# A change to a kernel

A Trainium2 kernel in Tile. Each change is traced through the code before it is run; then its result is given, and at the end why.

## The inputs

From the reference program:

~~~python
D_MODEL = 1024
BATCH = 1
SEQ = 512
DEPTH = 2
N_META = 16
Q_BLOCK = 128
GROUP_HEAD_DIM = 64
D_MIX = D_MODEL
ATTN_HEADS = 8
ATTN_HEAD_DIM = 64
D_ATTN = ATTN_HEADS * ATTN_HEAD_DIM
D_CONV = D_MIX // 4
D_SC = D_MIX - D_ATTN - D_CONV
CONV_KERNEL = 31
SC_KERNEL = 3
D_FF = 2816
FFN_KERNEL = 3
RMS_EPS = 1e-6
LN_EPS = 1e-5
IN_SPLITS = (D_ATTN, D_ATTN, D_ATTN, ATTN_HEADS,
             D_CONV, D_CONV,
             D_SC, D_SC, D_SC)
D_IN = sum(IN_SPLITS)
NEG_INF = -1e30
kernel_name = "hymba_style_fox_conformer_shortconv_hybrid"
_drawn_inputs = setup_inputs
def setup_inputs(seed: int = 0) -> dict:
    key = jax.random.key(seed)
    ks = jax.random.split(key, 20)
    f32 = jnp.float32
    def nrm(k, shape, scale):
        return jax.random.normal(k, shape, f32) * scale
    def gain(k, shape):
        return 1.0 + 0.05 * jax.random.normal(k, shape, f32)
    x = jax.random.normal(ks[0], (BATCH, SEQ, D_MODEL), f32)
    meta_tokens = nrm(ks[1], (N_META, D_MODEL), 1.0)
    col_scale = np.ones((D_IN,), np.float32)
    f0 = 3 * D_ATTN
    col_scale[f0:f0 + ATTN_HEADS] = 0.1
    w_in = nrm(ks[2], (DEPTH, D_MODEL, D_IN), D_MODEL ** -0.5) * jnp.asarray(col_scale)
    b_forget = jax.random.uniform(ks[3], (DEPTH, ATTN_HEADS), f32, 3.0, 6.0)
    return {
        "x": x,
        "meta_tokens": meta_tokens,
        "mix_pre_g": gain(ks[4], (DEPTH, D_MODEL)),
        "mix_post_g": gain(ks[5], (DEPTH, D_MODEL)),
        "w_in": w_in,
        "b_forget": b_forget,
        "a_dw_w": nrm(ks[6], (DEPTH, CONV_KERNEL, D_CONV), CONV_KERNEL ** -0.5),
        "a_dw_b": nrm(ks[7], (DEPTH, D_CONV), 0.02),
        "a_ln_g": gain(ks[8], (DEPTH, D_CONV)),
        "a_ln_b": nrm(ks[9], (DEPTH, D_CONV), 0.02),
        "a_pw_w": nrm(ks[10], (DEPTH, D_CONV, D_CONV), D_CONV ** -0.5),
        "sc_conv_w": nrm(ks[11], (DEPTH, SC_KERNEL, D_SC), SC_KERNEL ** -0.5),
        "head_g": gain(ks[12], (DEPTH, D_MIX)),
        "w_out": nrm(ks[13], (DEPTH, D_MIX, D_MODEL), D_MIX ** -0.5),
        "ffn_pre_g": gain(ks[14], (DEPTH, D_MODEL)),
        "ffn_post_g": gain(ks[15], (DEPTH, D_MODEL)),
        "ffn_w_up": nrm(ks[16], (DEPTH, D_MODEL, 2 * D_FF), D_MODEL ** -0.5),
        "ffn_conv_w": nrm(ks[17], (DEPTH, FFN_KERNEL, 2 * D_FF), FFN_KERNEL ** -0.5),
        "ffn_w_down": nrm(ks[18], (DEPTH, D_FF, D_MODEL), D_FF ** -0.5),
    }
def setup_inputs(seed=0):
    import zlib
    import numpy as np
    out = dict(_drawn_inputs(seed))
    spreads = {}
    factors = {'a_ln_b': 4.381}
    for name, (base, spread) in spreads.items():
        noise = np.random.default_rng([zlib.crc32(name.encode()), seed]).standard_normal(out[name].shape)
        drawn = base * np.exp(spread * noise) if base else spread * noise
        out[name] = __import__('jax').numpy.asarray(drawn.astype(out[name].dtype))
    for name, factor in factors.items():
        out[name] = (out[name] * factor).astype(out[name].dtype)
    return out
~~~

## The kernel

This version passes the check below. Parts that the changes do not touch are left out, as marked.

~~~python
from collections import deque
from contextlib import ExitStack
import concourse.bass as bass
import concourse.tile as tile
from concourse import mybir
from concourse._compat import with_exitstack
from concourse.masks import make_identity, make_upper_triangular
F32 = mybir.dt.float32
F32R = mybir.dt.float32r
BF16 = mybir.dt.bfloat16
AF = mybir.ActivationFunctionType
ALU = mybir.AluOpType
P = 128
D = 1024
KD = D // P
L = 528
N_META = 16
H = L // 2
# ... lines 19 to 21 left out
CK = 31
# ... lines 23 to 88 left out
def wide_ids(chunks):
    out = set(range(1, FIRST["ffn_w_down"]))
    for i, c in enumerate(chunks):
        if c[0] == "w_out" or (c[0] == "ffn_w_down" and c[2] + c[3] == NF):
# ... lines 93 to 95 left out
            if m == KD - 1:
                out.update(range(i + 2, i + 1 + FIRST[c[0]]))
# ... lines 98 to 103 left out
    def __init__(self, time=None):
        self.time = time
# ... lines 106 to 115 left out
        if self.open or any(u.time is None for u in self.users):
            return None
        return max((u.time for u in self.users), default=0.0)
class Ring:
    def __init__(self, bufs, taken=()):
        bufs = range(bufs) if isinstance(bufs, int) else bufs
        self.slots = deque(Slot() for _ in range(len(bufs) - len(taken)))
# ... lines 123 to 127 left out
        slot.buf = self.slots.popleft().buf
        self.slots.append(slot)
class When:
    def __init__(self, get):
        self.get = get
    @property
    def time(self):
        toks = self.get()
        return None if toks is None else Flow.ready(toks)
# ... lines 137 to 148 left out
class Flow:
# ... lines 150 to 159 left out
    def op(self, eng, us, fn, after=(), prio=1, lat=0.0, takes=()):
        tok = Tok()
        self.n += 1
        waits = list(after) + [Head(r) for r, _ in takes]
        self.pend.setdefault(eng, []).append((prio, self.n, us, fn, waits, tok, lat, self.now, takes))
        self.free.setdefault(eng, 0.0)
        return tok
    def mm(self, us):
        self.pe += us
        return Tok(self.pe + 0.17)
    def thread(self, gen, first=False):
        self.threads.insert(0 if first else len(self.threads), [gen, [Tok(self.pe)]])
    def grab(self, ring, slot=None):
# ... lines 173 to 189 left out
        return all(t[0] in self.lasting for t in self.threads) and all(o[0] >= 2 for ops in self.pend.values() for o in ops)
    def run(self, stop=None):
        while True:
# ... lines 193 to 216 left out
            if eng is not None:
                self.pend[eng].remove(o)
                _, _, us, fn, _, tok, lat, _, takes = o
# ... lines 220 to 222 left out
                self.free[eng] = start + us
                tok.time = start + us + lat
# ... lines 225 to 245 left out
def tile_hybrid_trunk(ctx: ExitStack, tc: tile.TileContext, xT, wflat, pv_d, out):
# ... lines 247 to 249 left out
    def T(pool, shape, dt, tag, bufs=None):
        uid[0] += 1
        kw = {} if bufs is None else {"bufs": bufs}
        return pool.tile(list(shape), dt, tag=tag, name=f"{tag}_{uid[0]}", **kw)
    const = ctx.enter_context(tc.tile_pool(name="const", bufs=1))
    keep = ctx.enter_context(tc.tile_pool(name="keep", bufs=1))
    wp = ctx.enter_context(tc.tile_pool(name="wp", bufs=3))
# ... lines 257 to 305 left out
    flow = Flow()
# ... lines 307 to 309 left out
    def half_sl(hf):
        return slice(H * hf, H * (hf + 1))
    def load_h(pool, src, prio=0):
        t = T(pool, [P, KD, L], F32, "h", 1)
        at = {(hf, k0): flow.op("sp", dma_us(2 * H), lambda k0=k0, hf=hf: nc.sync.dma_start(
            t[:, k0:k0 + 2, half_sl(hf)], src[:, k0:k0 + 2, half_sl(hf)]), prio=prio + 3 * hf, lat=dma_lat(2 * H))
# ... lines 316 to 337 left out
        return T(wx[0], [P, WCHUNK], F32R, tag) if i in wide else T(wp, [P, CHUNK], F32R, tag)
    def prep_one():
# ... lines 340 to 345 left out
        raw = T(wp, [P, CHUNK], F32, "raw", 3)
        nc.sync.dma_start(raw[:, :sz], wflat[offs[i]:offs[i] + P * sz].rearrange("(p s) -> p s", p=P))
        hi, lo = wtile(i, "whi"), wtile(i, "wlo")
        nc.scalar.copy(hi[:, :sz], raw[:, :sz])
# ... lines 350 to 358 left out
    def split_ahead():
# ... lines 360 to 363 left out
        raw = T(wp, [P, CHUNK], F32, "raw", 3)[:, :z - a]
        nc.sync.dma_start(raw, wflat[offs[i]:offs[i] + P * sz].rearrange("(p s) -> p s", p=P)[:, a:z])
        hi, lo = (T(wx[0], [P, WCHUNK], F32R, tag)[:, :z - a] for tag in ("whi", "wlo"))
        nc.scalar.copy(hi, raw)
# ... lines 368 to 381 left out
    def act(us, fn, *after, **kw):
        return flow.op("act", us, fn, after, **kw)
    def dve(us, fn, *after, **kw):
        return flow.op("dve", us, fn, after, **kw)
    def gp(us, fn, *after, **kw):
        return flow.op("pool", us, fn, after, **kw)
    def dma(out, in_, *after, **kw):
        return flow.op("sp", 0.35, lambda: nc.sync.dma_start(out, in_), after, **kw)
    class Early:
# ... lines 391 to 394 left out
        def begin(self, hf, i, *after):
# ... lines 396 to 398 left out
            flow.thread(self.steps(hf, i, after))
            flow.lasting.append(flow.threads[-1][0])
        def steps(self, hf, i, after):
            a, z = self.spans[hf]
            halves = (hf,) if a >= H * hf and z <= H * (hf + 1) else (0, 1)
            there = {k: When(lambda k=k: [t for h in halves for t in self.y_at[k, h]]
# ... lines 405 to 430 left out
        flow.now = flow.pe = max([flow.now, flow.pe] + list(flow.free.values()))
# ... lines 432 to 447 left out
    def plan_block(i, prio):
# ... lines 449 to 452 left out
        slot = Slot()
# ... lines 454 to 463 left out
        def high():
            box["hi"] = wtile(i, "whi")
            nc.scalar.copy(box["hi"][:, :sz], box["raw"][:, :sz])
        def low():
            lo = wtile(i, "wlo")
            nc.vector.tensor_sub(lo[:, :sz], box["raw"][:, :sz], box["hi"][:, :sz].bitcast(F32))
# ... lines 470 to 481 left out
        got = flow.op(queue, dma_us(sz), load, behind if queue == "wdma" else (), prio=prio, lat=dma_lat(sz), takes=[(raws, slot)])
        if queue == "sp":
            behind[:] = [got]
        a = act(act_us(sz), high, got, *fetched, prio=prio, takes=[(ring, b.slot)])
        filled[:] = [a]
        b.tok = dve(dve_us(sz), low, a, prio=prio)
# ... lines 488 to 509 left out
    class First:
# ... lines 511 to 514 left out
        def alone(self, hf, both, *ids):
            slots = [(yield from flow.grab(pring[0]["mm" if both else "s"], self.slot[hf, ids[0]]))]
            t = mmt(slots[0].buf) if both else psum[:, slots[0].buf]
            for j, i in enumerate(ids):
                self.ps[hf, i] = t[:, j, :self.n[hf]] if both else t[:, :self.n[hf]]
                yield [self.ws[i].tok]
                for k in range(KD):
                    yield [When(lambda: self.at.get((hf, k)))]
# ... lines 523 to 525 left out
        def steps(self, hf, *group):
# ... lines 527 to 538 left out
            for k in range(KD):
                yield [When(lambda: self.at.get((hf, k - k % 2)))]
# ... lines 541 to 548 left out
    class Norms:
# ... lines 550 to 559 left out
        def square(self, key, k, src, n, *after, prio=1):
            apart = self.alone.get(key, self.apart.get(key[0], 0))
            s = self.sums.setdefault(key, {"parts": {}})
            us = act_us(2 * n)
# ... lines 564 to 567 left out
            if k == 0:
                a = act(us, lambda: squares(lambda: T(self.pool, [P, 2, H], F32, "acc", 2)[:, :, :n]), *after,
                        prio=prio, takes=[(self.acc, slot)])
                s["acc"], s["at"] = box, a
            else:
                a = act(us, lambda: squares(lambda: self.c_tile(n)), *after, prio=prio, takes=[(self.c, slot)])
                if k < KD - 2 * apart:
                    s["at"] = dve(dve_us(2 * n), lambda: nc.vector.tensor_add(s["acc"]["c"], s["acc"]["c"], box["c"]),
                                  a, s["at"], prio=prio)
# ... lines 577 to 584 left out
            box, slot = {"tiles": (0,)}, Slot()
# ... lines 586 to 591 left out
        def factor(self, key, n, out=None):
# ... lines 593 to 597 left out
            for j in range(n_parts):
                yield [When(lambda: there(j))]
# ... lines 600 to 604 left out
                tiles = box.get("tiles", (0, 1))
# ... lines 606 to 611 left out
            us, vs = act_us(n), dve_us(n)
# ... lines 613 to 616 left out
            a = act(us, ln, tok, prio=-1, takes=[(self.rs, mine)])
            b = act(us, lambda: nc.scalar.activation(s["t"], s["t"], AF.Exp, scale=-0.5), a, prio=-1)
            c = act(us, lambda: nc.scalar.activation(s["r"], s["t"], AF.Square), b, prio=-1)
# ... lines 620 to 632 left out
    def pre_norm(norms, key, hg, hg_at, a, z, at, hf, prio):
# ... lines 634 to 636 left out
        def pair(k, prio):
# ... lines 638 to 641 left out
            c = act(act_us(2 * n), lambda: nc.scalar.copy(hi, y), f, prio=prio)
# ... lines 643 to 646 left out
    def post_norm(norms, key, nkey, h, h_at, a, z, yp, g, g_next, at, hf, prio, out_at, y_out, on_pe=()):
# ... lines 648 to 693 left out
        for k in on_pe:
# ... lines 695 to 698 left out
            out_at[hf, k] = act(act_us(2 * n), lambda k=k, t=t: nc.scalar.copy(h[:, k:k + 2, a:z], t),
# ... lines 700 to 704 left out
    class Front:
        def __init__(self, pool, first):
            self.pool, self.first, self.at = pool, first, {}
            self.conv, self.apads, self.sigs = [], [], []
            for j in range(2):
                self.sigs.append(T(pool, [P, L], F32, ("sccx", "cxp")[j]))
                apad = T(pool, [P, L + CK - 1], F32, "apad", 2)
                nc.gpsimd.memset(apad[:, :CK - 1], 0.0)
                self.apads.append(apad)
                self.conv.append(T(pool, [P, L], F32, "cacc", 2))
        def gated(self, hf, j, tok, rz=None, rz_at=None):
            first, us = self.first, act_us(H)
            sig = self.sigs[j][:, half_sl(hf)]
            gate, got = first.ps[hf, 2 * j], first.ps[hf, 2 * j + 1]
# ... lines 719 to 722 left out
            b = act(us, lambda: nc.scalar.activation(sig, src, AF.Exp, scale=-1.0), b)
            a = b if rz is None else a
            b = act(us, lambda: nc.scalar.activation(sig, sig, AF.Ln, bias=c_one), b)
            b = act(us, lambda: nc.scalar.activation(sig, sig, AF.Exp, scale=-1.0), b)
            if rz is not None:
                b = dve(dve_us(H), lambda: nc.vector.tensor_mul(sig, sig, rz), b, prio=0)
            self.at[hf, j] = d = dve(dve_us(H), lambda: nc.vector.tensor_mul(
                self.apads[j][:, CK - 1 + H * hf:CK - 1 + H * (hf + 1)], got, sig), b, prio=0)
            for i in range(2):
                first.slot[hf, 2 * j + i].close(a, d)
    def mixer(l, ypool, first, close_first, spans, front, rz0_at):
# ... lines 734 to 739 left out
        if not begun_front:
            front = Front(ms.enter_context(tc.tile_pool(name=f"mq{l}", bufs=1, reuse_waits="tile")), first)
        mq = front.pool
        mp = ms.enter_context(tc.tile_pool(name=f"mp{l}", bufs=1, reuse_waits="tile"))
# ... lines 744 to 746 left out
        conv, apads, gated_at, gated = front.conv, front.apads, front.at, front.gated
        def tap(j, i):
            src = apads[j][:, i:i + L]
            if i == 0:
                nc.vector.tensor_scalar(conv[j], in0=src, scalar1=col("a_dw_w", CK * j),
                                        scalar2=col("a_dw_b", j), op0=ALU.mult, op1=ALU.add)
            else:
                nc.vector.scalar_tensor_tensor(conv[j], in0=src, in1=conv[j], scalar=col("a_dw_w", CK * j + i),
                                               op0=ALU.mult, op1=ALU.add)
        taps = []
        def conv_taps():
            last = [gated_at[1, j] for j in range(2)]
            for i in range(CK):
                for j in range(2):
                    last[j] = dve(stt_us(L), lambda j=j, i=i: tap(j, i), last[j], prio=4 if i < CK - LATE else 0.5)
            taps.extend(last)
        def renorm(k):
            c = half_sl(0)
# ... lines 765 to 773 left out
            a = act(act_us(2 * H), lambda: nc.scalar.copy(hi, box["t"]), d, prio=1)
# ... lines 775 to 792 left out
        flow.thread(firsts())
        flow.run(lambda: not flow.threads)
        sc, sc_at = {}, {}
        def sc_c(j):
            t = sc[j] = T(mq, [P, L], F32, "sccx")
            def use(hf, ps, tok, rz=None):
                c = half_sl(hf)
# ... lines 800 to 802 left out
                    return [e]
                sc_at[j, "c", hf] = act(act_us(H), lambda: nc.scalar.copy(t[:, c], ps), tok)
                return [sc_at[j, "c", hf]]
            return use
        def sc_x(j):
            t = sc[j]
            cx = T(mq, [P, L + 2], F32, "cxp")
            nc.gpsimd.memset(cx[:, :2], 0.0)
            got = []
            def shift(i):
                if i == 2:
                    nc.vector.tensor_scalar(t, in0=cx[:, 2:], scalar1=col("sc_w", 3 * j + 2), scalar2=None, op0=ALU.mult)
                else:
                    nc.vector.scalar_tensor_tensor(t, in0=cx[:, i:i + L], scalar=col("sc_w", 3 * j + i), in1=t,
                                                   op0=ALU.mult, op1=ALU.add)
            def use(hf, ps, tok, rz=None):
                c = half_sl(hf)
                got.append(dve(dve_us(H), lambda: nc.vector.tensor_mul(cx[:, 2 + H * hf:2 + H * (hf + 1)], ps, t[:, c]),
                               tok, sc_at[j, "c", hf], prio=0))
                if hf:
                    d = got
                    for i in (2, 0, 1):
                        d = [dve(stt_us(L), lambda i=i: shift(i), *d, prio=3)]
                    sc_at[j, "x"] = d[0]
                return [got[-1]]
            return use
        def sc_b(j):
            t = sc[j]
            def use(hf, ps, tok):
                c = half_sl(hf)
                d = dve(dve_us(H), lambda: nc.vector.tensor_mul(t[:, c], ps, t[:, c]), tok, sc_at[j, "x"], prio=0)
                sc_at[j, "b", hf] = d
                if hf:
                    flow.thread(sc_norm(j), True)
                return [d]
            return use
        evacs = []
        for i, make in ((4, sc_c), (5, sc_x)):
            use = make(0)
            for hf in range(2):
                evacs += use(hf, first.ps[hf, i], first.tok[hf, 5], rz0 if hf == 0 else None)
        flow.run(lambda: all(t.time is not None for t in evacs + renormed + list(gated_at.values())))
        close_first()
        ap = ms.enter_context(tc.tile_pool(name=f"ap{l}", bufs=1, side="right", reuse_waits="tile"))
        banks = {"mm": Ring((0, 1)), "s1": Ring((3, 4)), "st": Ring((5, 6)), "acc": Ring((2, 7))}
        rings = {"p": Ring(NPT), "rs": Ring(2)}
        def bank(kind):
            slot = yield from flow.grab(banks[kind])
            return psum[:, slot.buf], slot
        def proj(use):
            blk = yield from flow_w()
            w = blk.w
            for hf in range(2):
                d, slot = yield from bank("mm")
                d = d[:, :H]
                for k in range(KD):
                    mm3({hf: d}, w, [k], u_rhs, start=k == 0, stop=k == KD - 1)
                    tok = flow.mm(3 * mm_us(H))
                    if k < KD - 1:
                        yield
                if hf:
                    blk.slot.close(tok)
                slot.close(*use(hf, d, tok))
                yield
        def ytiles(i):
            return (T(ypool, [P, L], F32R, f"yhi{i}"), T(ypool, [P, L], F32R, f"ylo{i}"))
        def rsq(x, slot, eps, tok, prio=1):
            mine = Slot()
            box = {}
            us = act_us(H)
            def ln():
                box["r"], box["t"] = (T(mp, [P, H], F32, f"rs_{i}", 2) for i in "rt")
                nc.scalar.activation(box["r"], x, AF.Ln, bias=c_eps[eps] if eps else 0.0)
            a = act(us, ln, tok, prio=prio, takes=[(rings["rs"], mine)])
            b = act(us, lambda: nc.scalar.activation(box["r"], box["r"], AF.Exp, scale=-0.5), a, prio=prio)
            c = act(us, lambda: nc.scalar.activation(box["t"], box["r"], AF.Square), b, prio=prio)
            d = dve(dve_us(H), lambda: nc.vector.scalar_tensor_tensor(
                box["t"], in0=x, scalar=eps, in1=box["t"], op0=ALU.add, op1=ALU.mult), c, prio=prio)
            slot.close(a, d)
            e = dve(dve_us(H), lambda: nc.vector.scalar_tensor_tensor(
                box["t"], in0=box["t"], scalar=3.0, in1=box["r"], op0=ALU.subtract, op1=ALU.mult), d, prio=prio)
            return box, mine, e
        def head_norm(i, yt, hf, x, slot, eps, tok):
            if hf == 0:
                y[i] = ytiles(i)
            yhi, ylo = y[i]
            c = half_sl(hf)
            box, mine, e = rsq(x, slot, eps, tok)
            f = dve(stt_us(H), lambda: nc.vector.scalar_tensor_tensor(
                yt[:, c], in0=yt[:, c], scalar=gcol("head_g", i), in1=box["t"], op0=ALU.mult, op1=ALU.mult), e)
            mine.close(f)
            g = act(act_us(H), lambda: nc.scalar.copy(yhi[:, c], yt[:, c]), f)
            d = dve(dve_us(H), lambda: nc.vector.tensor_sub(ylo[:, c], yt[:, c], yhi[:, c].bitcast(F32)), g)
            y_at[i, hf] = [g, d]
            return d
        def plain_head_norm(i, yt, sq, toks, waits=()):
            sqs = [act(act_us(H), lambda hf=hf: nc.scalar.activation(sq[:, half_sl(hf)], yt[:, half_sl(hf)], AF.Square),
                       toks[hf], *waits) for hf in range(2)]
            out = []
            for hf in range(2):
                yield [sqs[hf]]
                ps, slot = yield from bank("mm")
                nc.tensor.matmul(ps[:, :H], lhsT=bd, rhs=sq[:, half_sl(hf)], start=True, stop=True)
                out.append(head_norm(i, yt, hf, ps[:, :H], slot, RMS_EPS, flow.mm(4 * mm_us(H))))
                yield
            return out
        def sc_norm(j):
            sq = T(mq, [P, L + 2], F32, "cxp")[:, :L]
            yield from plain_head_norm(6 + j, sc[j], sq, [sc_at[j, "b", hf] for hf in range(2)])
            sc_done[j] = True
        sc_done = {}
        fx = T(ap, [P, 5, HEADS], F32, "fx")
        nc.gpsimd.memset(fx, 0.0)
        vals = T(ap, [P, 5, HEADS, DH], F32, "vals")
        nc.gpsimd.memset(vals[:, 4], 0.0)
        pw_place[0] = lambda: T(ap, [P, 1024], F32R, "pw")
        gt = T(ap, [P, 5, HEADS], F32, "gt")
        causal = T(ap, [P, 400], BF16, "causal")
        nc.gpsimd.memset(causal, 0.0)
        nc.gpsimd.affine_select(out=causal[:, 400 - P:], in_=causal[:, 400 - P:], compare_op=ALU.is_ge, fill=NEG, base=0,
                                pattern=[[-1, P]], channel_multiplier=1)
        kh = [[T(ap, [P, L], F32R, f"k{i}{p}") for p in range(2)] for i in range(4)]
        qh = [[T(ap, [P, L], F32R, f"q{i}{p}") for p in range(2)] for i in range(4)]
        def rows(hd):
            main = DH * (hd % 2)
            aux = DH - main
            return slice(main, main + DH), slice(aux, aux + DH), slice(aux + 32, aux + 33)
        for i in range(4):
            _, other, mrow = rows(i)
            aux = other.start
            mset(kh[i][0][other], 0.0)
            mset(kh[i][0][mrow], 1.0)
            mset(qh[i][0][aux:aux + 32], 1.0)
            mset(qh[i][0][aux + 32:aux + 64], 0.0)
        g_hl = [T(mp, [P, L], F32, "sq", 2)[:HEADS].bitcast(F32R) for _ in range(2)]
        pts = [T(ap, [P, P0[5]], F32, f"p{i}") for i in range(NPT)]
        for t in pts:
            nc.gpsimd.memset(t[:, P0[4]:], 0.0)
        v_at = {}
        def v_proj(j):
            blks = []
            for _ in range(2):
                blks.append((yield from flow_w()))
            wv = [b.w for b in blks]
            nw = wv[0][0].shape[-1]
            fs, vs = [], []
            def out(b, n, ps, tok):
                src = ps[:n, :256].rearrange("p (h d) -> p h d", d=DH)
                c = _COLS["b_forget"]
                a = act(act_us(256), lambda: nc.scalar.copy(vals[:n, b, 4 * j:4 * j + 4], src), tok)
                vs.append(a)
                if nw == 256:
                    return [a]
                fs.append(dve(0.2, lambda: nc.vector.tensor_add(fx[:n, b, :], ps[:n, 256:nw], pv[:n, c:c + HEADS]),
                              tok, prio=0))
                return [a, fs[-1]]
            for b in range(5):
                n = min(P, L - P * b)
                ps, slot = yield from bank("mm")
                for k in range(KD):
                    w = wv[k // 4]
                    for p, (wi, ui) in enumerate(((0, 0), (0, 1), (1, 0))):
                        nc.tensor.matmul(ps[:n, :nw],
                                         lhsT=(uhi, ulo)[ui][:, k, P * b:P * b + n],
                                         rhs=w[wi][:, k % 4, :],
                                         start=k == 0 and p == 0, stop=k == KD - 1 and p == 2)
                    tok = flow.mm(3 * mm_us(nw))
# ... lines 970 to 977 left out
            if nw > 256:
                flow.thread(forget_gate(fs), True)
        def forget_gate(toks):
# ... lines 981 to 1000 left out
            for b0, b1 in ((0, 3), (3, 5)):
# ... lines 1002 to 1008 left out
                a = act(act_us(w), lambda ps=ps, c=c, w=w: nc.scalar.copy(g_hl[0][:, c], ps[:HEADS, :w]),
# ... lines 1010 to 1026 left out
        def q_proj(j):
            free = [When(lambda hd=hd: st_at.get(hd)) for hd in (2 * j - 4, 2 * j - 3)] if j > 1 else [zero]
# ... lines 1029 to 1039 left out
            def use(hf, ps, tok):
                out = []
                for hd in (2 * j, 2 * j + 1):
                    c = half_sl(hf)
# ... lines 1044 to 1054 left out
        def k_proj(j):
            def high(hd, c, ps):
                main = rows(hd)[0]
                nc.scalar.copy(kh[hd % 4][0][main, c], ps[main])
# ... lines 1059 to 1062 left out
            def use(hf, ps, tok):
                out = []
                for hd in (2 * j, 2 * j + 1):
                    c = half_sl(hf)
# ... lines 1067 to 1083 left out
        def maxima():
            for hd in range(HEADS):
                yield [When(lambda: k_at.get(hd)), When(lambda: q_at[hd] if hd // 2 in k2_at else None),
                       When(lambda: gate_at.get(hd))] + ([When(lambda: begun.get(hd - 1))] if hd else [])
# ... lines 1088 to 1168 left out
        def weighing():
            flat = slice(N_META, L)
            for pr in range(HEADS // 2):
                pair = (2 * pr, 2 * pr + 1)
                yield [When(lambda: v_at.get(pr // 2))] + [When(lambda hd=hd: p_at.get((hd, "all"))) for hd in pair]
# ... lines 1174 to 1179 left out
                us = 0.18
                for b in range(5):
                    s0 = max(N_META, P * b)
                    val = lambda hd, b=b: vals[:, b, hd, :]
                    if b == 0:
                        both(z[:, :N_META], val, lambda hd: p_box[hd][:, :N_META], True, True)
                        us += 0.22
                    both(x[:, s0 - N_META:L - N_META], val,
                         lambda hd, b=b, s0=s0: p_box[hd][:, P0[b] + s0 - P * b:P0[b + 1]], b == 0, b == 4)
                    us += max(0.22, 4 * mm_us(L - s0))
# ... lines 1190 to 1194 left out
                us += 0.44 + 4 * mm_us(P - N_META) + 4 * mm_us(L - P)
                tok = flow.mm(us)
# ... lines 1197 to 1199 left out
                yt, sq = T(mp, [P, L], F32, "yta", 2), T(mp, [P, L], F32, "sq", 2)
                s2 = T(mp, [P, L], F32, "s2", 1)
                zq = T(mp, [P, 2 * N_META], F32, "zq", 2)
                waits = norm_at.get(pr - 2, [zero])
                w = L - N_META
                a = act(act_us(w), lambda: nc.scalar.activation(s2[:, flat], y[:, :w], AF.Square), tok, *s2_at, prio=0)
                c = act(act_us(w), lambda: nc.scalar.activation(sq[:, flat], x[:, :w], AF.Square), tok, *waits, prio=0)
                g = act(act_us(2 * N_META), lambda: nc.scalar.activation(zq, z[:, :2 * N_META], AF.Square), tok, prio=0)
                h0 = act(act_us(N_META), lambda: nc.scalar.copy(yt[:, :N_META], z[:, :N_META]), tok, *waits)
                h1 = act(act_us(w), lambda: nc.scalar.copy(yt[:, flat], x[:, :w]), tok, *waits)
                d0 = dve(0.19, lambda: nc.vector.tensor_add(sq[:, :N_META], zq[:, :N_META], zq[:, N_META:]), g, *waits, prio=0)
                d1 = dve(dve_us(w), lambda: nc.vector.tensor_add(sq[:, flat], sq[:, flat], s2[:, flat]), a, c, prio=0)
                y_slot.close(a)
                x_slot.close(c, h1)
                z_slot.close(g, h0)
                s2_at[:] = [d1]
                att[pr] = yt, sq
                acc_at[pr] = [h0, h1, d0, d1]
                yield
        s2_at = []
        def exponentials():
            for hd in range(HEADS):
                yield [When(lambda: max_at.get(hd)), When(lambda: q2_at.get(hd))]
                for b in range(5):
                    spans = [(0, N_META), (N_META, L)] if b == 0 else [(P * b, L)]
                    for s0, s1 in spans:
                        tok = yield from logits(hd, b, s0, s1)
                        begun[hd] = [tok]
                        if b == 4:
                            st_at[hd] = [tok]
                        yield
        def att_norms():
            for pr in range(HEADS // 2):
                yield [When(lambda: acc_at.get(pr))]
                yt, sq = att[pr]
                toks, out = [], []
                for hf in range(2):
                    ps, slot = yield from bank("s1")
                    nc.tensor.matmul(ps[:, :H], lhsT=bd, rhs=sq[:, half_sl(hf)], start=True, stop=True)
                    toks.append(flow.mm(4 * mm_us(H)))
                    out.append(head_norm(pr, yt, hf, ps[:, :H], slot, 0.0, toks[-1]))
                    yield
                norm_at[pr] = out + toks
        def conv_tail(blk):
            w = blk.w
            yield taps
            a2 = [ytiles(4), ytiles(5)]
            sq = [T(mq, [P, L + CK - 1], F32, "apad", 2) for _ in range(2)]
            us, vs = act_us(H), dve_us(H)
            at = {}
            for hf in range(2):
                c = half_sl(hf)
                ps, slot = yield from bank("mm")
                for j in range(2):
                    nc.tensor.matmul(ps[:, :H], lhsT=om_c, rhs=conv[j][:, c], start=j == 0, stop=j == 1)
                tok = flow.mm(8 * mm_us(H))
                subs = []
                for j in range(2):
                    subs.append(dve(vs, lambda j=j, ps=ps, c=c: nc.vector.tensor_sub(
                        conv[j][:, c], conv[j][:, c], ps[:, :H]), tok))
                    at[hf, j] = act(us, lambda j=j, c=c: nc.scalar.activation(sq[j][:, c], conv[j][:, c], AF.Square), subs[-1])
                slot.close(*subs)
                yield
            done = {}
            def silu(j, c, box, mine, e):
                n, s = conv[j][:, c], sq[j][:, c]
                f = dve(stt_us(H), lambda: nc.vector.scalar_tensor_tensor(
                    n, in0=n, scalar=gcol("a_ln_g", j), in1=box["t"], op0=ALU.mult, op1=ALU.mult), e)
                mine.use(f)
                f = dve(vs, lambda: nc.vector.tensor_scalar(n, in0=n, scalar1=col("a_ln_b", j), scalar2=None, op0=ALU.add), f)
                g = act(us, lambda: nc.scalar.activation(s, n, AF.Exp, scale=-1.0), f)
                g = act(us, lambda: nc.scalar.activation(s, s, AF.Ln, bias=c_one), g)
                g = act(us, lambda: nc.scalar.activation(s, s, AF.Exp, scale=-1.0), g)
                f = dve(vs, lambda: nc.vector.tensor_mul(n, n, s), g)
                g = act(us, lambda: nc.scalar.copy(a2[j][0][:, c], n), f)
                return dve(vs, lambda: nc.vector.tensor_sub(a2[j][1][:, c], n, a2[j][0][:, c].bitcast(F32)), g)
            for hf in range(2):
                c = half_sl(hf)
                yield [at[hf, 0], at[hf, 1]]
                ps, slot = yield from bank("mm")
                for j in range(2):
                    nc.tensor.matmul(ps[:, :H], lhsT=om_c, rhs=sq[j][:, c], start=j == 0, stop=j == 1)
                box, mine, e = rsq(ps[:, :H], slot, LN_EPS, flow.mm(8 * mm_us(H)))
# ... lines 1283 to 1306 stand in the diff
                    yield from v_proj(j)
                elif kind == "q":
                    yield from q_proj(j)
                elif kind == "k":
                    yield from k_proj(j)
                elif kind == "pw":
                    blk = yield from flow_w()
                    flow.thread(conv_tail(blk), True)
                else:
                    if j == 1 and kind == "sc_c":
                        yield [When(lambda: [zero] if 0 in sc_done else None)]
                    yield from proj({"sc_c": sc_c, "sc_x": sc_x, "sc_b": sc_b}[kind](j))
        over = set()
        def then(name, gen):
            yield from gen
            over.add(name)
            if over >= {"maxima", "fill"} and 0 not in early.t and name in ("maxima", "fill"):
                pair = list(banks["mm"].slots)
                banks["mm"].slots = banks["s1"].slots
                early.begin(0, PAIRS[0], *pair)
            if over == {"maxima", "fill", "exponentials"}:
                early.begin(1, PAIRS[1], *banks["st"].slots)
        for g in (then("maxima", maxima()), weighing(), att_norms(), then("exponentials", exponentials()),
                  then("fill", fill())):
            flow.thread(g)
        flow.run(lambda: len(over) == 3 and flow.settled())
        return y, y_at, early
    def finish(norms, h, h_at, spans, ks, rhs, y_at, yp, gpost, gpre, nsplit, first=None, rz=None, scaled=None,
               early=None):
        merge = rz is None
        ws = blocks_w(KD) if early is None else early.ws + blocks_w(KD - 2)
        if first is not None:
            first.ws = blocks_w(FIRST["ffn_w_down" if merge else "w_out"])
        n = [z - a for a, z in spans]
        out_at = {}
        def evac(m, hf, src, tok, slot):
            a, z = spans[hf]
            d = yp[:, m:m + 2, a:z]
            if merge:
                e = dve(dve_us(2 * n[hf]), lambda: nc.vector.tensor_add(d, d, src), tok, prio=0)
                slot.close(e)
                a = norms.square(("y", hf), m, d, n[hf], e, prio=0)
                y_out[hf, m] = [act(act_us(n[hf]) + 0.06, lambda i=i: nc.scalar.activation(
                    d[:, i, :], d[:, i, :], AF.Copy, scale=gpost[:, m + i:m + i + 1]), a, prio=0.6 * hf) for i in range(2)] if GA else []
                return
            es = [act(act_us(n[hf]) + 0.06, lambda i=i: nc.scalar.activation(
                d[:, i, :], src[:, i, :], AF.Copy, scale=gpost[:, m + i:m + i + 1]), tok, prio=0) for i in range(2)]
            slot.close(norms.square(("y", hf), m, src, n[hf], tok, prio=0), *es)
            y_out[hf, m] = es
        y_out = {}
        rz0_at = []
        alone = merge and first is None
        if alone:
            norms.alone["y", 1] = 1
        def evac_alone(m, i, src, tok):
            hf = 1
            a, z = spans[hf]
            d = yp[:, m + i, a:z]
            e = dve(dve_us(n[hf]), lambda: nc.vector.tensor_add(d, d, src), tok, prio=0)
            b = norms.square_alone(("y", hf), 1 + i, d, n[hf], e, prio=0)
            y_out.setdefault((hf, m), []).append(act(act_us(n[hf]) + 0.06, lambda: nc.scalar.activation(
                d, d, AF.Copy, scale=gpost[:, m + i:m + i + 1]), b, prio=0.6))
            return e
        def products():
            m1 = KD - nsplit
            for m0, z in [(m, m + 2) for m in range(0, m1, 2)] + [(m1, KD)]:
                for hf in range(2):
                    if m0 == 0 and early is not None:
                        yield [When(lambda: early.tok.get(hf))]
                        evac(0, hf, early.t[hf][:, :, :n[hf]], early.tok[hf][0], early.slot[hf])
                        continue
                    if m0 == 0:
                        if hf:
                            continue
                        slots = []
                        for _ in range(2):
                            slots.append((yield from flow.grab(pring[0]["mm"])))
                        t = [mmt(x.buf) for x in slots]
                        for group in (ks[:-1], ks[-1:]):
                            for h in range(2):
# ... lines 1387 to 1418 left out
        def ends(hf):
# ... lines 1420 to 1438 left out
        for hf in range(2):
            flow.thread(ends(hf))
        flow.thread(products())
        if first is not None:
            flow.thread(first_half(first, not merge))
# ... lines 1444 to 1465 left out
    ypool = ctx.enter_context(tc.tile_pool(name="yg", bufs=1))
# ... lines 1467 to 1469 left out
    front = Front(ms.enter_context(tc.tile_pool(name="mq0", bufs=1, reuse_waits="tile")), first)
    with tc.tile_pool(name="pre", bufs=2, reuse_waits="tile") as sp, tc.manual_schedule(engines=every):
# ... lines 1472 to 1492 left out
        for hf in range(2):
            for k in range(0, KD, 2):
                reads.setdefault((hf, k), []).append(
                    norms.square(("h", hf), k, h[:, k:k + 2, half_sl(hf)], H, h_at[hf, k], prio=0.3 + 0.3 * hf))
        def normed(hf, prio):
            c = half_sl(hf)
# ... lines 1499 to 1502 left out
            for k in range(0, KD, 2):
# ... lines 1504 to 1508 left out
                hi = act(act_us(2 * H), lambda k=k: nc.scalar.copy(uhi[:, k:k + 2, c], h[:, k:k + 2, c]), *f,
# ... lines 1510 to 1516 left out
        rz_at = When(lambda: [norms.sums["h", 0]["r_at"]] if "r_at" in norms.sums["h", 0] else None)
# ... lines 1518 to 1524 left out
        flow.thread(normed(0, 1.2))
        flow.thread(normed(1, 0.7))
        flow.thread(opening())
        flow.run(flow.settled)
        rz0_at = [norms.sums["h", 0]["r_at"]]
    for l in range(DEPTH):
# ... lines 1531 to 1546 left out
        with tc.tile_pool(name=f"fp{l}", bufs=2, reuse_waits="tile") as fp:
# ... lines 1548 to 1563 left out
            def scaled_half(hf, r_at):
                a, z = i_spans[hf]
                for i, t in enumerate(zs):
                    d = dve(dve_us(z - a), lambda i=i, t=t: nc.vector.tensor_mul(
                        t[:, off + a - i0:off + z - i0], first.ps[hf, i], rz[:, a:z]), r_at,
                        When(lambda i=i: [first.tok[hf, i]] if (hf, i) in first.tok else None), prio=hf)
# ... lines 1570 to 1592 left out
            def ffn_gate(f):
# ... lines 1594 to 1606 left out
                nc.scalar.copy(ghi, cs[0])
# ... lines 1608 to 1611 left out
            for part, nf in enumerate(PARTS):
# ... lines 1613 to 1626 left out
                if part < len(PARTS) - 1:
                    for m in range(KD):
# ... lines 1629 to 1636 left out
                        if part == 0:
                            nc.scalar.copy(d, src)
# ... lines 1639 to 1656 left out
def kernel(**inputs):
# ... lines 1658 to 1692 left out
    got = r.results[0]["out_0_dram"]
    return np.ascontiguousarray(got.transpose(2, 1, 0).reshape(1, L - N_META, D))
~~~

## The check

Each version is built for the chip and then run in the instruction-level simulator with its race detector on. The run must end, and the outputs must be finite and agree with the reference within bounds. A version can fail by a data race, a semaphore race, a deadlock, NaN or inf, wrong values, a read of memory that it has not written, or a refusal by the build. The simulator fills memory that was never written with NaN and refuses most reads of bytes that still belong to an earlier tile. Tile gives a tile its slot at its first write; tiles of one tag take their slots in the order in which the code first writes them, while other ready work may be reordered; a deadlock over slots is found when the kernel is built.

## Change 1, to the kernel above

~~~diff
--- before.py
+++ after.py
@@ -1283,24 +1283,24 @@
                 done[hf] = [silu(j, c, box, mine, e) for j in range(2)]
                 mine.close()
                 yield
-            yts, got = [], {}
-            ends = done[0] + done[1]
-            for m in range(2):
-                yield ends
-                yt = T(mq, [P, L], F32, "cacc", 2)
-                for hf in range(2):
+            got = {}
+            for hf in range(2):
+                yield done[hf]
+                if not hf:
+                    yts = conv
+                    sqs = [t[:, :L] for t in sq]
+                    for m in range(2):
+                        flow.thread(plain_head_norm(4 + m, yts[m], sqs[m], [
+                            When(lambda m=m, h=h: [got[m, h]] if (m, h) in got else None) for h in range(2)]), True)
+                for m in range(2):
                     ps, slot = yield from bank("mm")
                     mm3({hf: ps[:, :H]}, w, range(2), lambda b, k, hf: a2[k][b][:, half_sl(hf)],
                         cols=slice(P * m, P * (m + 1)))
                     tok = flow.mm(6 * mm_us(H))
-                    got[m, hf] = act(us, lambda ps=ps, yt=yt, hf=hf: nc.scalar.copy(yt[:, half_sl(hf)], ps[:, :H]), tok)
+                    got[m, hf] = act(us, lambda ps=ps, m=m, hf=hf: nc.scalar.copy(yts[m][:, half_sl(hf)], ps[:, :H]), tok)
                     slot.close(got[m, hf])
                     yield
-                yts.append(yt)
             blk.slot.close(tok)
-            for m in range(2):
-                sq = T(mq, [P, L + CK - 1], F32, "apad", 2)[:, :L]
-                flow.thread(plain_head_norm(4 + m, yts[m], sq, [got[m, hf] for hf in range(2)]), True)
         def fill():
             for kind, j in mixer_steps()[2:]:
                 if kind == "v":
~~~

### Trace

1. The diff, in order.
 - It removes `yts, got = [], {}`, `ends = done[0] + done[1]` and `yield ends`. With them go the new tile `T(mq, [P, L], F32, "cacc", 2)` and the wait for both halves.
 - The loop order becomes `hf` outside, `m` inside, with `yield done[hf]`.
 - At hf 0, `yts = conv` and `sqs` are views of the two live `sq` tiles (tag "apad"). Two `plain_head_norm` threads start at once, with `When` tokens.
 - The copies out of PSUM now go to `yts[m][:, half]`, that is `conv[m]`.
 - It removes the late `sq` tile and the late `flow.thread(plain_head_norm(...))`, which stood after `blk.slot.close(tok)`.

2. Names and shapes. `sq[j]` is [128, 558], so `t[:, :L]` is [128, 528], as before. `yts` is bound at hf 0 and read by the copy lambdas through the closure. `m` and `hf` are bound by default arguments. `sq` is no longer rebound, so `silu`'s `sq[j]` stays right. No name is missing.

3. Is a `When` legal as an op's wait? `scaled_half` passes `When(...)` to `dve(...)` in the same place. The getter gives None until `(m, h)` is in `got`, then a list. That suits `return None if toks is None else Flow.ready(toks)`.

4. Are the bytes of `conv` still wanted when overwritten? At hf 0, got[m, 0] writes columns 0..263 of conv[m]. Their last readers are `scalar.copy(a2[j][0][:, c], n)` and `tensor_sub(a2[j][1][:, c], n, ...)` for hf 0. `done[0]` holds that subtraction for j = 0 and 1, and the subtraction waits for the copy. The hf 1 silu works on columns 264..527. The hf 1 copy follows `yield done[1]`. The halves are disjoint and both are ordered.

5. The same for `sq`. The square of hf 0 writes sq[m] columns 0..263 after got[m, 0], which follows the last `tensor_mul(n, n, s)` of hf 0. The hf 1 square waits for got[m, 1], after `done[1]`. The mean matmul over `sq[j][:, c]` is older still. Nothing of `sq` is lost.

6. Tags "cacc" and "apad" now get fewer tiles: two each fewer, and no new request. Space does not rise.

7. Operands: ScalarE reads PSUM and writes fp32 SBUF; TensorE reads `sq` from SBUF as before. All are legal.

8. Next, what `plain_head_norm` does for its first half. It calls `head_norm(4 + m, yt, hf, ...)`, and there `if hf == 0: y[i] = ytiles(i)`. `ytiles(4)` requests tags `yhi4` and `ylo4` from `ypool`, a pool with `bufs=1`. `a2 = [ytiles(4), ytiles(5)]` took those same four tags. So y[4] needs the slots that a2[0] holds, and y[5] those of a2[1].

9. When is a2 finished? Every `mm3(..., range(2), lambda b, k, hf: a2[k][b][:, half_sl(hf)])` reads both a2[0] and a2[1]. Four trips are made: (hf, m) = (0,0), (0,1), (1,0), (1,1). The last reader of all four tiles is trip (1,1).

10. Before the change, the norm threads were created after trip (1,1), so every a2 reader was issued before the first write of the new yhi4. `yield ends` and the late thread start were therefore the order on the slot. Both are gone.

11. What now orders the new write after trip (1,1)? The write is `g = act(..., scalar.copy(yhi[:, c], yt[:, c]), f)` with hf 0. Its chain is got[m, 0], square, matmul, Ln, Exp, Square, three DVE steps, copy. No token of hf 1 is in it. `ypool` has no Ring, so `takes` does not guard it either. The order rests on modelled times alone.

12. Could the times keep it right regardless? On one side stand about ten sequential steps after `done[0]`, each near 0.3 to 0.5 us. On the other stand the lag of `done[1]` behind `done[0]`, plus two bank grabs and two mm3 groups of 6 matmuls.

13. The grabs come from `"mm": Ring((0, 1))`, just two banks. `fill`'s `proj` keeps one through 8 steps of three matmuls. The norm threads, inserted at the front, also use this ring: `slot.close(a, d)` frees a bank only after Ln, Exp, Square and the first DVE step. If norm m=0 and norm m=1 hold both banks, trip (1,0) waits for the first `d`. Only two DVE steps then remain before the copy into yhi4, and trip (1,1) still needs a second bank. That is a tight contest in each of the two layers. The scheduler's selection lines are left out, so its exact result cannot be computed.

14. If the copy is emitted first, what follows? Tile gives y[4]'s slot only when all accessors of a2[0] are done, including trip (1,1). The ScalarE copy then blocks its in-order queue. The PE reaches trip (1,1) only after earlier matmuls, and it needs a bank evacuated on ScalarE, or a `sq` squared there. Any such ScalarE op emitted after the copy closes a cycle: ScalarE waits for PE, PE for ScalarE. The build reports this as a slot deadlock. With nothing emitted behind the copy, on ScalarE or VectorE, that trip (1,1) needs, the inversion would be harmless.

15. Correction to the breadth of step 14: the hf 1 silu copies into a2 are likely issued before the yhi4 copy, since their chain started earlier. The cycle would more likely run through a bank release than through them.

16. Remaining places. `blk.slot.close(tok)` still follows the last mm3. In `rings["rs"]`, both silu `rsq` requests precede those of the norms, so no ring order is inverted. y_at[4, hf] and y_at[5, hf] are still set by `head_norm`.

17. Weighing. The in-place reuse of `conv` and `sq` is sound. The fault expected first is the single-slot overlap of `yhi4/ylo4/yhi5/ylo5`: new tiles may be written while a2's second half is still to be read. No printed line prevents it, and only favourable modelled times would. The forecast is a slot deadlock at build, with a real chance that the schedule happens to keep the order.

Verdict before the run: it deadlocks (chance of passing: 35 in 100).

### Result

The version deadlocked.

~~~text
DeadlockException: Deadlock detected!
Tile raw_316_2856 (needed by I-2857, InstDMACopy from kernel.py::460) is waiting for a slot of tag 'raw' of pool 'wp' (bufs=3); all of that tag's slots are held by raw_258_2319, raw_272_2473, raw_308_2793.
Tile yhi4_280_2577 (needed by I-2651, InstTensorCopy from kernel.py::894) is waiting for a slot of tag 'yhi4' of pool 'yg' (bufs=1); all of that tag's slots are held by yhi4_242_2228.
If the tiles on a line above must be live at the same time, raise bufs= for their tag or give some of them another tag.
  line 1690, in kernel: with tile.TileContext(nc, schedule_with_timeline_sim=True) as tc:
~~~

## Trying a fix

Steps 8, 9, 11 and 14 hold: `yhi4_280_2577` is y[4], asked for in `head_norm`, and `yhi4_242_2228`, which holds the `bufs=1` slot of `yg`, is a2[0]. The copy into `yhi` must wait for `got[1, 1]`; only that wait is missing.

~~~diff
--- before.py
+++ after.py
@@ -883,5 +883,5 @@
                 box["t"], in0=box["t"], scalar=3.0, in1=box["r"], op0=ALU.subtract, op1=ALU.mult), d, prio=prio)
             return box, mine, e
-        def head_norm(i, yt, hf, x, slot, eps, tok):
+        def head_norm(i, yt, hf, x, slot, eps, tok, free=()):
             if hf == 0:
                 y[i] = ytiles(i)
@@ -892,9 +892,9 @@
                 yt[:, c], in0=yt[:, c], scalar=gcol("head_g", i), in1=box["t"], op0=ALU.mult, op1=ALU.mult), e)
             mine.close(f)
-            g = act(act_us(H), lambda: nc.scalar.copy(yhi[:, c], yt[:, c]), f)
+            g = act(act_us(H), lambda: nc.scalar.copy(yhi[:, c], yt[:, c]), f, *free)
             d = dve(dve_us(H), lambda: nc.vector.tensor_sub(ylo[:, c], yt[:, c], yhi[:, c].bitcast(F32)), g)
             y_at[i, hf] = [g, d]
             return d
-        def plain_head_norm(i, yt, sq, toks, waits=()):
+        def plain_head_norm(i, yt, sq, toks, waits=(), free=()):
             sqs = [act(act_us(H), lambda hf=hf: nc.scalar.activation(sq[:, half_sl(hf)], yt[:, half_sl(hf)], AF.Square),
                        toks[hf], *waits) for hf in range(2)]
@@ -904,5 +904,5 @@
                 ps, slot = yield from bank("mm")
                 nc.tensor.matmul(ps[:, :H], lhsT=bd, rhs=sq[:, half_sl(hf)], start=True, stop=True)
-                out.append(head_norm(i, yt, hf, ps[:, :H], slot, RMS_EPS, flow.mm(4 * mm_us(H))))
+                out.append(head_norm(i, yt, hf, ps[:, :H], slot, RMS_EPS, flow.mm(4 * mm_us(H)), free))
                 yield
             return out
@@ -1292,5 +1292,6 @@
                     for m in range(2):
                         flow.thread(plain_head_norm(4 + m, yts[m], sqs[m], [
-                            When(lambda m=m, h=h: [got[m, h]] if (m, h) in got else None) for h in range(2)]), True)
+                            When(lambda m=m, h=h: [got[m, h]] if (m, h) in got else None) for h in range(2)],
+                            free=[When(lambda: [got[1, 1]] if (1, 1) in got else None)]), True)
                 for m in range(2):
                     ps, slot = yield from bank("mm")
~~~

`got[1, 1]` exists only after trip (1,1) is issued, so every read of a2 precedes the first write of y[4] and y[5]. The wait stands after `f`, which closes the rs slot, and the bank closes at `d`, so the held copy keeps neither from trip (1,1). Squares and norms of half 0 still start early. The tile count is unchanged. The remaining risk is a different schedule that exposes an order in the left-out `Early` or weight-ring lines. Chance of passing: 82 in 100.

The patched version passed the check.

The run confirms that the slot deadlock is gone with the copy held for `got[1, 1]`; it was not run on a chip. The patch cures the fault, and the early in-place squares and norm steps stay. Half 0's `yhi` and `ylo` writes cannot overlap the half 1 trips with or without the wait, because the one slot is held until trip (1,1) has read `a2`. Waiting for the evacuation `got[1, 1]`, which follows the last `mm3`, is slightly later than the slot itself needs. The risk in `Early` and the weight rings was a guess at left-out lines; no fault showed there.

## Why change 1 failed

The deciding rule is the message's: a tile waits until the slot of its tag is free, and `ypool` has one slot per tag. An order of issue that puts every reader of `a2` before the first write of the tile that follows it is safe. With the write first, the build deadlocks where a remaining reader needs work that is queued behind that write. Formerly the late `flow.thread(...)` gave the safe order; `yield ends` put the silu's writes of `a2` before the trips. The `raw` line is likely a consequence, since these raw tiles are released by split ops, in `plan_block` the `nc.scalar.copy(box["hi"][:, :sz], box["raw"][:, :sz])` and the `tensor_sub` behind it.

On a chip. The build stops while the instructions are being ordered, so no program exists and nothing reaches a chip.

The trace in hindsight. The forecast was right. Steps 8 to 11 decided it: one slot for `yhi4`, and no hf 1 token before the new write. The result settles step 13's doubt about modelled times: the order did invert. The patched version supplies that missing token and passes, which bears the cause out. Step 10 is wrong to count `yield ends` as part of the order on the slot: it stood before the trips that read `a2`, and the late thread start alone kept the new write behind them. Steps 12, 13 and 15 guessed at times and at the closing path, because the selection lines are left out; the bank-release path of step 15 remains unproved. Step 14 did not foresee the `raw` line. Step 6's count of tiles holds for the two tags it names, "cacc" and "apad"; the second requests for `yhi4`, `ylo4`, `yhi5` and `ylo5` stood in the kernel before the change too, and only their order against the `a2` readers moved.

To carry over. When a consumer thread is started earlier than the last reader of a tile, check every tile that the consumer's helpers allocate under a tag whose slots are all still held. Find what issues its first write after the last reader of the tile that holds the slot, such as a token or the place where the thread starts, or show that nothing this reader needs is queued behind that write.
